# A change to a kernel

A Trainium2 kernel in raw Bass. Each change is traced through the code before it is run; then its result is given, and at the end why.

## The inputs

From the reference program:

~~~python
D_MODEL = 1024
BATCH = 1
SEQ = 256
DEPTH = 2
HEAD_DIM = 64
ROPE_THETA = 10000.0
RET_HEADS = 4
RET_DK = 64
RET_DV = 64
RET_CHUNK = 128
SWA_Q_HEADS = 6
SWA_KV_HEADS = 2
SWA_WINDOW = 128
SWA_BLOCK = 128
MLA_HEADS = 6
MLA_Q_RANK = 384
MLA_KV_RANK = 256
MLA_NOPE = 64
MLA_ROPE = 32
MLA_V = 64
MLA_BLOCK = 128
RET_W = RET_HEADS * RET_DV
SWA_W = SWA_Q_HEADS * HEAD_DIM
MLA_W = MLA_HEADS * MLA_V
D_MIX = RET_W + SWA_W + MLA_W
IN_SIZES = (
    RET_HEADS * RET_DK,
    RET_HEADS * RET_DK,
    RET_W,
    RET_W,
    SWA_Q_HEADS * HEAD_DIM,
    SWA_KV_HEADS * HEAD_DIM,
    SWA_KV_HEADS * HEAD_DIM,
    MLA_Q_RANK,
    MLA_KV_RANK,
    MLA_ROPE,
)
IN_COLS = sum(IN_SIZES)
N_EXPERTS = 16
N_GROUPS = 4
EXPERTS_PER_GROUP = N_EXPERTS // N_GROUPS
TOP_K = 2
D_EXPERT = 256
DEEPNORM_ALPHA = (2 * DEPTH) ** 0.25
DEEPNORM_BETA = (8 * DEPTH) ** -0.25
LN_EPS = 1e-5
RMS_EPS = 1e-6
NEG_INF = -1e30
N_HEADS = 8
N_KV_HEADS = 2
GQA_GROUP = N_HEADS // N_KV_HEADS
def setup_inputs(seed=0):
    out = dict(first_inputs(seed))
    for name, value in second_inputs(seed + 1).items():
        if name != "x":
            out[name + "_2"] = value
    return out
def setup_inputs(seed=0):
    import zlib
    import numpy as np
    out = dict(_drawn_inputs(seed))
    spreads = {}
    factors = {'ret_gn_w': 8.0,
     'swa_sinks': 8.0,
     'mla_q_norm_w': 5.607,
     'mla_kv_norm_w': 5.541,
     'b_gate_2': 8.0,
     'attn_sink_2': 23.925}
    for name, (base, spread) in spreads.items():
        noise = np.random.default_rng([zlib.crc32(name.encode()), seed]).standard_normal(out[name].shape)
        drawn = base * np.exp(spread * noise) if base else spread * noise
        out[name] = __import__('jax').numpy.asarray(drawn.astype(out[name].dtype))
    for name, factor in factors.items():
        out[name] = (out[name] * factor).astype(out[name].dtype)
    return out
~~~

## The kernel

This version passes the check below. Parts that the changes do not touch are left out, as marked.

~~~python
import numpy as np
import concourse.bass as bass
from concourse import mybir
from contextlib import ExitStack
F32 = mybir.dt.float32
F32R = mybir.dt.float32r
I32 = mybir.dt.int32
ACT = mybir.ActivationFunctionType
ALU = mybir.AluOpType
AX = mybir.AxisListType
P = 128
T = 256
NC = T // P
D = 1024
DK = D // P
DEPTH = 2
# ... lines 17 to 117 left out
    for n, (name, signal) in enumerate(jobs):
# ... lines 119 to 126 left out
class Signal:
    def __init__(self, sem, per_layer, first=0):
        self.sem, self.per_layer, self.first = sem, per_layer, first
    def after(self, l, n):
        return l * self.per_layer + (n + self.first)
def program(nc, a, out):
    ctx = ExitStack()
    with ctx:
        def sb(name, shape, dt=F32):
            return ctx.enter_context(nc.sbuf_tensor("sb_" + name, shape, dt))
        def signal(name, per_layer=0, first=0):
            return Signal(ctx.enter_context(nc.semaphore(name)), per_layer, first)
# ... lines 139 to 143 left out
        op_hi = sb("op_hi", [P, DK, T], F32R)
        op_lo = sb("op_lo", [P, DK, T], F32R)
# ... lines 146 to 156 left out
        cur2 = sb("cur2", [P, 28])
# ... lines 158 to 188 left out
        ident = c("ident")
# ... lines 190 to 216 left out
        by_k = lambda t: t.rearrange("p (k q) -> p k q", k=DK)
# ... lines 218 to 227 left out
        xT2 = xg_flat[:, 4096:6144].rearrange("p (k t) -> p k t", k=DK)
# ... lines 229 to 249 left out
        hot = take(32).rearrange("p (c e) -> p c e", c=NC)
        gates = take(32).rearrange("p (c e) -> p c e", c=NC)
        gsum, grec = take(2), take(2)
        slot_of = take(32).rearrange("p (c e) -> p c e", c=NC)
        ss2, rms2, ss_raw1, ss_raw2 = take(2), take(2), take(4), take(4)
        rden = take(16)
        slot_gates = take(PAIRS)
# ... lines 257 to 262 stand in the diff
            return bank[(5, 6, 7, 4, 5, 6, 7, 5)[k]]
        def late_bank(k):
            return bank[(6, 7, 6)[k] if k < 3 else 5]
        x_in = [signal(f"x_in{ch}") for ch in range(NC)]
        ident_in, block_in, block2_in = signal("ident_in"), signal("block_in"), signal("block2_in")
        cols_in, small_in, zero_set, set_up = signal("cols_in"), signal("small_in"), signal("zero_set"), signal("set_up")
        stored = signal("stored")
# ... lines 270 to 275 stand in the diff
            ("x_ready", 4, 2), ("cols", 1, 0), ("cur", 1, 0), ("opT", 8, 0), ("op_hi", 4, 0), ("op_lo", 4, 0),
            ("blk_c0", 5, 0), ("proj", 10, 0), ("ss_raw", 4, 0), ("ssq", 1, 0), ("rstd", 1, 0), ("latT", 3, 0),
            ("lat_hi", 3, 0), ("lat_lo", 3, 0), ("mla_q", 4, 0), ("mla_kv", 8, 0),
            ("sk2", 1, 0), ("mla_rot", 1, 0), ("ret_rot", 1, 0),
            ("job", len(JOBS1), 0), ("copied", 23, 0), ("masked", 12, 0), ("weighted", 4, 0),
            ("mix_hi", 5, 0), ("mix_lo", 5, 0), ("ret_out", 1, 0), ("negm", 4, 0), ("exped", 4, 0),
            ("probs", 4, 0), ("silu_g", 1, 0), ("ret_var", 1, 0), ("ret_rstd", 1, 0), ("ro", 1, 0),
# ... lines 283 to 285 left out
            ("gathered", 2 * DK, 0), ("xg_a", 4, 0), ("xg_d", 12, 0), ("gates", 1, 0), ("slot", PAIRS, 0), ("of_slot", PAIRS, 0),
# ... lines 287 to 289 left out
        ):
            F[name] = signal("f_" + name, n, first)
        G = {}
        for name, n, first in (
            ("x_ready", 12, 2), ("cur", 1, 0), ("opT", 16, 0), ("op_hi", 16, 0), ("op_lo", 16, 0),
# ... lines 295 to 301 left out
        ):
            G[name] = signal("g_" + name, n, first)
        final_ss, final_rstd = signal("final_ss"), signal("final_rstd")
        final_scaled, final_a, final_d = signal("final_scaled"), signal("final_a"), signal("final_d")
# ... lines 306 to 309 left out
        def split_hi(act, raw_count, number, slot, first=HALF, second=HALF, parts=(0, 1)):
            for i, (r, h) in enumerate(halves((raw[slot], whi[slot]), first, second)):
# ... lines 312 to 316 left out
                nc.scalar.activation(h, r, ACT.Copy).then_inc(hi_made.sem, 1)
        def split_lo(dve, number, slot, first=HALF, second=HALF, parts=(0, 1)):
            for i, (r, h, o) in enumerate(halves((raw[slot], whi[slot], wlo[slot]), first, second)):
# ... lines 320 to 327 left out
        def moe_done(engine, l, s, layers_ago=0):
            done = F["done_b" if s % 2 else "done_a"]
            engine.wait_ge(done.sem, done.after(l, s // 2 + 1 - layers_ago * (MOE // 2)))
# ... lines 331 to 341 left out
        def _(sp):
            sp.dma_start(ident, a["constants"][:, 0:P]).then_inc(ident_in.sem, 16)
# ... lines 344 to 368 left out
            for l in range(DEPTH):
# ... lines 370 to 388 left out
                for i, name in enumerate(("ln1_g", "ln1_b")):
                    sp.wait_ge(F["x_ready"].sem, F["x_ready"].after(l, 0))
# ... lines 391 to 408 left out
                expert_slab(BLOCK_SLOT, lambda: sp.wait_ge(F["weighted"].sem, F["weighted"].after(l, RH)))
# ... lines 410 to 416 left out
                expert_slab(XT_SLOT, lambda: sp.wait_ge(F["logit"].sem, F["logit"].after(l, 8)))
                for i, name in enumerate(("ln2_g", "ln2_b")):
                    sp.wait_ge(F["ln1"].sem, F["ln1"].after(l, 4))
# ... lines 420 to 445 left out
            for l in range(DEPTH):
# ... lines 447 to 452 left out
                sp.wait_ge(G["x_ready"].sem, G["x_ready"].after(l, 0))
# ... lines 454 to 465 left out
                if l == DEPTH - 1:
                    sp.wait_ge(G["gate_in"].sem, G["gate_in"].after(l, 8))
# ... lines 468 to 476 left out
        def _(pool):
# ... lines 478 to 491 left out
            for ch in range(NC):
                pool.wait_ge(x_in[ch].sem, 16)
                pool.sem_inc(F["x_ready"].sem, 1)
# ... lines 495 to 517 left out
            for l in range(DEPTH):
                pool.wait_ge(F["ssq"].sem, F["ssq"].after(l, 1))
                nc.gpsimd.tensor_tensor(mla_rstd, ssq, half[:, 0:4], ALU.pow).then_inc(F["rstd"].sem, 1)
                pool.wait_ge(F["proj"].sem, F["proj"].after(l, 6))
# ... lines 522 to 527 left out
                pool.wait_ge(F["mla_q"].sem, F["mla_q"].after(l, 4))
                pool.wait_ge(F["mla_kv"].sem, F["mla_kv"].after(l, 8))
# ... lines 530 to 541 left out
                pool.wait_ge(F["proj"].sem, F["proj"].after(l, 8))
# ... lines 543 to 549 left out
                pool.wait_ge(F["ret_var"].sem, F["ret_var"].after(l, 1))
                nc.gpsimd.tensor_tensor(gn[:, 16:24], gn[:, 8:16], half[:, 0:8], ALU.pow).then_inc(F["ret_rstd"].sem, 1)
                for n in range(4):
                    pool.wait_ge(F["ln_var"].sem, F["ln_var"].after(l, n + 1))
# ... lines 554 to 557 left out
            for ch in range(NC):
                pool.wait_ge(F["x_ready"].sem, F["x_ready"].after(DEPTH, 2 * ch - 2))
                pool.sem_inc(G["x_ready"].sem, 1)
            def rms(l, stage):
                pool.wait_ge(G["ss"].sem, G["ss"].after(l, stage + 1))
                nc.gpsimd.tensor_tensor(rms2, ss2, half[:, 0:2], ALU.pow).then_inc(G["rstd"].sem, 1)
            for l in range(DEPTH):
                rms(l, 0)
                rms(l, 1)
                pool.wait_ge(G["proj"].sem, G["proj"].after(l, 4))
# ... lines 568 to 583 left out
        def _(pe):
            pe.wait_ge(zero_set.sem, 1)
            pe.wait_ge(ident_in.sem, 16)
            def wait(S, name, l, n):
                pe.wait_ge(S[name].sem, S[name].after(l, n))
# ... lines 589 to 595 left out
            def slab(number, slot, n, tiles, dst, opening, closing, c0_signal=None, hi=op_hi, lo=op_lo, before=None, paired=False, first_half=False):
                if not first_half:
                    slab_ready(number)
                for ch in range(NC):
                    for k, t in enumerate(tiles):
                        if before is not None:
                            before(ch, t)
                        if first_half and ch == 0 and k == 0:
                            pe.wait_ge(first_lo.sem, 1)
                        if first_half and ch == 0 and k == 1:
                            pe.wait_ge(lo_made.sem, number * 2 + (1 + 2 * RING))
                        if first_half and ch == 0 and k == len(tiles) // 2:
                            slab_ready(number)
                        tok = slice(ch * P, ch * P + P)
                        w = tile_pair(slot, k) if paired else tile(slot, n, (len(tiles) + 1) // 2, k, 0, n)
                        i = products(dst(ch), hi[:, t, tok], lo[:, t, tok], *w,
                                     opening and k == 0, closing and k == len(tiles) - 1)
# ... lines 613 to 624 stand in the diff
                    nc.tensor.matmul(bank[b][:, 0:n], ident, src, start=True, stop=True)
            def slabs_by_chunk(number, slot, dst, c0_signal, before, paired):
                for ch in range(NC):
                    for s in range(2):
                        at = (slot + s) % RING
                        if ch == 0:
                            slab_ready(number + s)
                        for k in range(4):
                            t = 4 * s + k
                            before(ch, t)
                            tok = slice(ch * P, ch * P + P)
                            w = tile_pair(at, k) if paired else tile(at, 512, 2, k, 0, 512)
                            i = products(dst(ch), op_hi[:, t, tok], op_lo[:, t, tok], *w, t == 0, t == DK - 1)
                        if ch == 1:
                            i.then_inc(slab_done.sem, 1)
                    if ch == 0:
                        i.then_inc(c0_signal.sem, 1)
# ... lines 642 to 644 left out
            def unit_transposes(S, l, before, n):
                pe.wait_ge(S["a"].sem, S["a"].after(l, 2 * n))
                for f in range(2):
                    for ch in range(NC):
                        i = nc.tensor.transpose(bank[AB][:, f * T + ch * P:f * T + ch * P + P], av[:, ch, f * P:f * P + P], ident)
                i.then_inc(S["aT"].sem, 1)
            def unit_down(S, l, number, slot, n, parts, closing=False, hi=act_hi, lo=act_lo, ends=None, done=True, between=None):
                pe.wait_ge(S["a_lo"].sem, S["a_lo"].after(l, n))
                slab_ready(number)
                for m, (ch, nh) in enumerate(parts):
# ... lines 655 to 657 left out
                    for k in range(2):
                        tok = slice(ch * P, ch * P + P)
                        i = products(ybank(ch, nh)[:, :], hi[:, k, tok], lo[:, k, tok],
# ... lines 661 to 673 left out
            def units(S, l, base, per_layer, j0, count, n0, before, parts, between=None, paired=True):
                num = lambda j: slab_number(base, per_layer, l, j)
                if l == 0 and j0 == 0:
                    slabs_by_chunk(num(0), 0, lambda ch: bank[HB + ch][:, :], S["h_c0"], before, paired)
                else:
                    unit_up(num(j0), j0 % RING, S["h_c0"], before, paired)
                open_sums()
                unit_transposes(S, l, 0, n0 + 1)
                with pe.Fori(1, count - 1) as u:
                    j = u * 3 + (j0 - 1)
                    unit_up(num(j), (j0 + 2) % RING, S["h_c0"], None, paired)
                    unit_down(S, l, num(j + 2), (j0 + 4) % RING, u + n0, by_chunk)
                    unit_transposes(S, l, 0, u + (n0 + 1))
                j = j0 + 3 * count - 4
                unit_up(num(j), (j0 + 2) % RING, S["h_c0"], None, paired)
                unit_down(S, l, num(j + 2), (j0 + 4) % RING, n0 + count - 1, by_chunk[0:2], done=False)
                unit_transposes(S, l, 0, n0 + count)
                unit_down(S, l, num(j + 2), (j0 + 4) % RING, n0 + count - 1, by_chunk[2:4])
                unit_down(S, l, num(j + 3), (j0 + 5) % RING, n0 + count, parts, True, last_hi, last_lo, S["y_part"], between=between)
# ... lines 693 to 703 left out
            def transposed_tiles(jobs, tiles):
                for o in range(0, len(tiles), 2):
                    b = jobs.take()
                    for n, view in enumerate(tiles[o:o + 2]):
                        for ch in range(NC):
                            v = view(ch)
                            i = nc.tensor.transpose(b[0:v.shape[1], n * T + ch * P:n * T + ch * P + P], v, ident)
                    jobs.done(i)
            far = []
# ... lines 713 to 729 stand in the diff
                def block1(b, j, before=None, halves=range(2), first_half=False):
                    n = BLOCKS1[b][1]
                    at = 2 * (b % 2)
                    for h in halves:
                        slab(num(j + h), (j + h) % RING, n, range(4 * h, 4 * h + 4), lambda ch: bank[at + ch][:, 0:n],
                             h == 0, h == 1, F["blk_c0"] if h else None, before=before, first_half=first_half and h == 0)
                if l == 0:
# ... lines 737 to 745 stand in the diff
                nc.tensor.transpose(bank[7][:, 0:n], rows_of[:, :], ident[0:n, 0:n]).then_inc(F["cols"].sem, 1)
                wait(F, "proj", l, 4)
                for t in range(5):
                    o = CQ + t * P
                    for ch in range(NC):
                        i = nc.tensor.transpose(bank[4 + t // 2][:, (t % 2) * T + ch * P:(t % 2) * T + ch * P + P], proj[:, ch, o:o + P], ident)
                    if t % 2 or t == 4:
                        i.then_inc(F["latT"].sem, 1)
                block1(2, 4)
                wait(F, "lat_lo", l, 3)
                for h in range(2):
                    slab(num(S1_UQ + h), (S1_UQ + h) % RING, 288, range(3), lambda ch: bank[2 + 4 * h + ch][:, 0:288], True, True, None, lat_hi, lat_lo)
                for h in range(2):
                    slab_ready(num(S1_UKV + h))
# ... lines 760 to 763 left out
                    for ch in range(NC):
                        dst = bank[2 * h + ch][:, 0:384]
                        for k in range(2):
                            tok = slice(ch * P, ch * P + P)
                            i = products(dst, lat_hi[:, 3 + k, tok], lat_lo[:, 3 + k, tok], *tile((S1_UKV + h) % RING, 384, 1, k, 0, 384), k == 0, k == 1)
# ... lines 769 to 774 left out
                block1(3, S1_RQ, halves=(0,))
# ... lines 776 to 781 left out
                def probs_transposed(S, group, s, nseg, nh):
                    wait(S, "probs", l, group + 1)
                    for seg in range(nseg):
                        b = jobs.take()
                        for h in range(nh):
                            i = nc.tensor.transpose(b[:, h * P:h * P + P], s[:, group % 2, h, seg * P:seg * P + P], ident)
                        jobs.done(i)
                def head_outputs(pairs, value, probs, tiles):
                    for o in range(0, len(tiles), 2):
                        b = jobs.take()
                        for n, t in enumerate(tiles[o:o + 2]):
# ... lines 793 to 805 left out
                for qc, kc in ((0, 0), (1, 0), (1, 1)):
                    both = jobs.take(), jobs.take()
                    for n in range(3):
                        for g, b in enumerate(both):
# ... lines 810 to 864 left out
                for tiles, ready in (((2, 3), 2), ((0, 1), 5)):
                    wait(F, "mix_lo", l, ready)
                    for ch in range(NC):
                        for t in tiles:
                            tok = slice(ch * P, ch * P + P)
# ... lines 870 to 872 left out
                for ch in range(NC):
                    for nh in range(2):
                        if ch == 0:
                            slab_ready(num(S1_OUT + 2 + nh))
                        for k in range(4):
                            tok = slice(ch * P, ch * P + P)
# ... lines 879 to 937 left out
                def expert_slabs(s):
                    for n in (s, s + 1):
                        pe.wait_ge(moe_in[n % MOE_RING].sem, moe_in[n % MOE_RING].after(l, 16 * (n // MOE_RING + 1)))
# ... lines 941 to 1023 left out
                def all_turn(p):
                    wait(F, "a", l, p + 1)
                    for e in range(2):
                        for f in range(2):
                            for ch in range(NC):
                                i = nc.tensor.transpose(bank[4 + e][:, f * T + ch * P:f * T + ch * P + P], all_a[:, e, ch, f::2], ident)
# ... lines 1030 to 1066 left out
                def general():
# ... lines 1068 to 1070 left out
                    for n in range(4):
                        ch, h = n // 2, n % 2
                        for j in range(4):
                            i = nc.tensor.transpose(bank[4 + n][:, j * P:j * P + P], of_slab(x[:, ch, :], 4 * h + j), ident)
# ... lines 1075 to 1084 left out
                    pe.sem_inc(F["gathered"].sem, DK)
                    pe.sem_inc(F["slot"].sem, PAIRS)
                    pe.sem_inc(F["y0_a"].sem, PAIRS)
                    pe.sem_inc(F["y0_b"].sem, PAIRS)
                with nc.body(f"usual{l}", valid_engines=[pe.engine]):
                    usual()
                    pe.br(f"joined{l}")
                nc.switch_bb(f"joined{l}")
                far.append((general, branch))
            for l in range(DEPTH):
# ... lines 1095 to 1103 stand in the diff
                        for ch in range(NC):
                            if n == 2 * h:
                                wait(G, "x_ready", l, part + ch + 1)
                            for k in range(2):
                                o = (2 * n + k) * P
                                i = nc.tensor.transpose(bank[banks + n][:, k * T + ch * P:k * T + ch * P + P], x[:, ch, o:o + P], ident)
                        i.then_inc(G["opT"].sem, 1)
                def pairs_ready(n0, banks=None, part=None):
                    def before(ch, t):
                        if ch == 0 and t % 2 == 0:
                            wait(G, "op_lo", l, n0 + t // 2 + 1)
                        if banks is not None and ch == 1 and t == 0:
# ... lines 1116 to 1122 stand in the diff
                units(G, l, BASE2, S2, 0, NU2, 0, first_ready, by_half, lambda: transposes_h(0, TPB, 0))
                def block2(b, j, at, before=None):
                    for h in range(2):
                        slab(num(j + h), (j + h) % RING, 512, range(4 * h, 4 * h + 4), lambda ch: bank[at + ch][:, :],
                             h == 0, h == 1, G["q_c0"] if h else None, before=before)
                block2(0, S2_Q, 0, pairs_ready(4, TPB, 2))
                slab(num(S2_KV), S2_KV % RING, 256, range(8), lambda ch: bank[2 + ch][:, 0:256], True, True, G["q_c0"])
# ... lines 1130 to 1135 left out
                def scores2(*segs):
                    for qc, kc in segs:
                        both = jobs.take(), jobs.take()
                        for n in range(4):
                            for g, b in enumerate(both):
# ... lines 1141 to 1161 left out
                def probs2(g):
                    wait(G, "probs", l, g + 1)
                    for seg in range(4):
                        b = jobs.take()
                        for n in range(4):
                            i = nc.tensor.transpose(b[:, n * P:n * P + P], s2[:, g, n, seg * P:seg * P + P], ident)
# ... lines 1168 to 1181 left out
                pool_branch = lambda nh: slab(num(S2_BR + nh), (S2_BR + nh) % RING, 512, range(4), lambda ch: ybank(ch, nh)[:, :], True, True,
# ... lines 1183 to 1211 left out
                def z_ready(ch, t):
                    if t % 4 == 0:
                        wait(G, "op_lo", l, 8 + 2 * (t // 4) + ch + 1)
# ... lines 1215 to 1237 left out
        def _(act):
            def wait(S, name, l, n):
                act.wait_ge(S[name].sem, S[name].after(l, n))
# ... lines 1241 to 1245 left out
            def units_hi(S, l, base, per_layer, j0, count, n0, col, more=True):
                num = lambda j: slab_number(base, per_layer, l, j)
# ... lines 1248 to 1251 left out
                def silu(u, last_slab, chunks=range(NC)):
                    for ch in chunks:
# ... lines 1254 to 1257 left out
                        nc.scalar.activation(sg[:, ch, :], bank[HB + ch][:, 0:FE], ACT.Silu,
                                             scale=1.0 if col is None else col(ch)).then_inc(S["sg"].sem, 1)
# ... lines 1260 to 1263 left out
                def hi_part(n, to=act_hi):
                    wait(S, "aT", l, n)
                    nc.scalar.activation(to.rearrange("p f t -> p (f t)"), bank[AB][:, :], ACT.Copy).then_inc(S["a_hi"].sem, 1)
# ... lines 1267 to 1279 left out
            def operand_hi_c(S, l, n0, banks, order=((0, 0), (0, 1), (1, 0), (1, 1)), hi=op_hi):
                for n, (ch, h) in enumerate(order):
                    wait(S, "opT", l, n0 + n + 1)
                    nc.scalar.activation(hi[:, 4 * h:4 * h + 4, ch * P:ch * P + P], bank[banks + 2 * ch + h][:, :].rearrange("p (k t) -> p k t", k=4),
                                         ACT.Copy).then_inc(S["op_hi"].sem, 1)
            for l in range(DEPTH):
                def block_out(b, j):
                    c0, n = BLOCKS1[b]
                    at = 2 * (b % 2)
                    for ch in range(NC):
                        if ch == 0:
                            wait(F, "blk_c0", l, b + 1)
                        else:
                            act.wait_ge(slab_done.sem, slab_number(0, S1, l, j + 1) + 1 + RING)
                        nc.scalar.activation(proj[:, ch, c0:c0 + n], bank[at + ch][:, 0:n], ACT.Copy).then_inc(F["proj"].sem, 1)
                def copies(dst, n0, count0):
                    for n, (d, rows, width) in enumerate(dst):
                        wait(F, "job", l, n0 + n + 1)
                        nc.scalar.activation(d, bank[4 + (n0 + n) % 4][0:rows, 0:width], ACT.Copy).then_inc(F["copied"].sem, 1)
# ... lines 1299 to 1318 left out
                if l == 0:
                    act.wait_ge(slab_done.sem, 1)
                    act.wait_ge(raw_in[0][0].sem, 16)
                    for h, made in enumerate((first_hi, hi_made)):
                        tile_of = slice(512 * h, 512 * h + 512)
                        nc.scalar.activation(whi[0][:, tile_of], raw[0][:, tile_of], ACT.Copy).then_inc(made.sem, 1)
# ... lines 1325 to 1352 left out
                for h in range(2):
                    act.wait_ge(slab_done.sem, slab_number(0, S1, l, S1_UQ + h) + 1 + RING)
                    for ch in range(NC):
                        nc.scalar.activation(proj[:, ch, MQ + 288 * h:MQ + 288 * h + 288], bank[2 + 4 * h + ch][:, 0:288], ACT.Copy,
                                             scale=mla_rstd[:, ch:ch + 1]).then_inc(F["mla_q"].sem, 1)
                    hi1(l, 9 + h)
                act.wait_ge(slab_done.sem, slab_number(0, S1, l, S1_UKV + 1) + 1 + RING)
                for h in (1, 0):
                    for ch in range(NC):
# ... lines 1362 to 1364 left out
                        for d, s in ((kd, kv[:, :, 0:MN]), (vd, kv[:, :, MN:128])):
                            nc.scalar.activation(d, s, ACT.Copy, scale=mla_rstd[:, 2 + ch:3 + ch]).then_inc(F["mla_kv"].sem, 1)
# ... lines 1367 to 1375 left out
                for n, h in enumerate(MLA_ORDER):
                    wait(F, "job", l, AT1["T_mla"] + n + 1)
                    nc.scalar.activation(mla_t[0:MD, h:h + MH + 1:MH, :], bank[4 + (AT1["T_mla"] + n) % 4][0:MD, :].rearrange("p (n t) -> p n t", n=2),
                                         ACT.Copy).then_inc(F["copied"].sem, 1)
# ... lines 1380 to 1395 left out
                def routing_out(n):
                    wait(F, "opT", l, 4 + n + 1)
                    ch, h = n // 2, n % 2
                    nc.scalar.activation(xT[:, 4 * h:4 * h + 4, ch * P:ch * P + P], bank[4 + n][:, :].rearrange("p (k t) -> p k t", k=4),
                                         ACT.Copy).then_inc(F["xT_a"].sem, 1)
                def logit_out(ch):
                    wait(F, "logit", l, 4 * ch + 4)
                    nc.scalar.activation(logits_t[:, ch, :], bank[4 + 2 * ch][:, 0:P], ACT.Copy).then_inc(F["logit_out"].sem, 1)
                def token_hi(ch):
                    nc.scalar.activation(tiles_of(xs_hi[:, ch, :, :]), by_slab(x[:, ch, :]), ACT.Copy).then_inc(F["xs_hi"].sem, 1)
# ... lines 1406 to 1416 left out
                for k in range(0, DK, 2):
                    wait(F, "gathered", l, k + 1)
                    nc.scalar.activation(xg[:, 0, k, :], gather_bank(k)[:, :], ACT.Copy).then_inc(F["xg_a"].sem, 1)
# ... lines 1420 to 1426 left out
                def down_hi(p, nh):
# ... lines 1428 to 1433 left out
                    nc.scalar.activation(pair_y[p][0][:, 512 * nh:512 * nh + 512], bank[6 + nh][:, :], ACT.Copy).then_inc(F["y_hi"].sem, 1)
                with act.If(size > CAP):
                    for n in range(4):
                        wait(F, "turned", l, n + 1)
                        ch, h = n // 2, n % 2
                        nc.scalar.activation(xT2[:, 4 * h:4 * h + 4, ch * P:ch * P + P], bank[4 + n][:, :].rearrange("p (k t) -> p k t", k=4),
                                             ACT.Copy).then_inc(F["xT2"].sem, 1)
# ... lines 1441 to 1450 left out
                with act.Else():
                    act.sem_inc(F["xT2"].sem, 4)
                    for p in range(PAIRS):
# ... lines 1454 to 1458 left out
                        for e, r in enumerate((slice(0, CAP), slice(CAP, P))):
                            nc.scalar.activation(slot_gates[r, p:p + 1], bank[5][r, T + e:T + e + 1], ACT.Copy)
                        nc.scalar.activation(of_slot[p], bank[5][:, 0:T], ACT.Copy).then_inc(F["of_slot"].sem, 1)
# ... lines 1462 to 1467 left out
            for l in range(DEPTH):
                def squares(stage):
                    for ch in range(NC):
                        act.drain()
                        if stage == 0:
                            wait(G, "x_ready", l, 0)
                        nc.scalar.activation(proj[:, ch, GA:GA + D], x[:, ch, :], ACT.Square, accum_out=ss_raw2[:, ch:ch + 1]).then_inc(G["ss_raw"].sem, 1)
                def operand_hi_k(stage, banks=TPB):
                    for n in range(4):
                        wait(G, "opT", l, (0, 4, 12)[stage] + n + 1)
                        for k in range(2):
                            t = 2 * n + k
                            i = nc.scalar.activation(op_hi[:, t, :], bank[banks + n][:, k * T:k * T + T], ACT.Copy,
                                                     scale=cur2[:, 8 * stage + t:8 * stage + t + 1])
                        i.then_inc(G["op_hi"].sem, 1)
                def column(ch):
                    return rms2[:, ch:ch + 1]
                wait(G, "cur", l, 1)
                if l == 0:
                    for n in range(4):
                        wait(G, "opT", l, n + 1)
# ... lines 1489 to 1495 stand in the diff
                squares(0)
                moe_done(act, DEPTH, last_use(WHI_SLOT[2]), 1)
                hi2(l, 2)
                wait(G, "rstd", l, 1)
                units_hi(G, l, BASE2, S2, 0, NU2, 0, column)
                operand_hi_k(1)
# ... lines 1502 to 1505 left out
                def block_out(b, j, c0, n, at):
                    for ch in range(NC):
# ... lines 1508 to 1511 left out
                        nc.scalar.activation(proj[:, ch, c0:c0 + n], bank[at + ch][:, 0:n], ACT.Copy, scale=column(ch)).then_inc(G["proj"].sem, 1)
                def copies(dst, n0):
                    for n, (d, width) in enumerate(dst):
                        wait(G, "job", l, n0 + n + 1)
                        nc.scalar.activation(d, bank[4 + (n0 + n) % 4][:, 0:width], ACT.Copy).then_inc(G["copied"].sem, 1)
# ... lines 1517 to 1545 left out
                for n in range(2):
                    job = AT2["mixed"] + n
                    wait(G, "job", l, job + 1)
                    for k in range(2):
                        t = 2 * n + k
                        i = nc.scalar.activation(lat_hi[:, t, :], bank[4 + job % 4][:, k * T:k * T + T], ACT.Copy, scale=cur2[:, 24 + t:25 + t])
# ... lines 1552 to 1558 left out
                for n in range(2):
                    job = AT2["o"] + n
                    wait(G, "job", l, job + 1)
                    nc.scalar.activation(op_hi[:, 2 * n:2 * n + 2, :].rearrange("p k t -> p (k t)"), bank[4 + job % 4][:, :], ACT.Copy).then_inc(G["mix_hi"].sem, 1)
# ... lines 1563 to 1580 left out
            def square(part, ch, o, n, to):
                act.wait_ge(G["x_ready"].sem, G["x_ready"].after(DEPTH - 1, 8 + part))
# ... lines 1583 to 1587 left out
            for ch, nh in ((0, 0), (1, 1)):
# ... lines 1589 to 1591 left out
                nc.scalar.activation(v, v, ACT.Copy, scale=rms2[:, ch:ch + 1]).then_inc(final_a.sem, 1)
        @block.vector
        def _(dve):
            tt, ts, stt = nc.vector.tensor_tensor, nc.vector.tensor_scalar, nc.vector.scalar_tensor_tensor
            def wait(S, name, l, n):
                dve.wait_ge(S[name].sem, S[name].after(l, n))
# ... lines 1598 to 1603 left out
            def units_lo(S, l, base, per_layer, j0, count, n0, col):
                def ahead(j_fixed, u, parts=(0, 1)):
                    split_lo(dve, l * per_layer + u * 3 + (base + j_fixed), j_fixed % RING, parts=parts)
                def activations(u, chunks=range(NC)):
                    for ch in chunks:
                        wait(S, "sg", l, u * 2 + (2 * n0 + ch + 1))
                        stt(out=av[:, ch, :], in0=bank[HB + ch][:, FE:2 * FE], scalar=col(u, ch), in1=sg[:, ch, :],
# ... lines 1611 to 1629 left out
                lo_part(n0 + count, last_lo, last_hi)
                return lambda j_fixed: ahead(j_fixed, count - 1)
            def operand_lo_c(S, l, n0, banks, order=((0, 0), (0, 1), (1, 0), (1, 1)), hi=op_hi, lo=op_lo):
                for n, (ch, h) in enumerate(order):
                    wait(S, "op_hi", l, n0 + n + 1)
                    part = (slice(None), slice(4 * h, 4 * h + 4), slice(ch * P, ch * P + P))
                    tt(lo[part], bank[banks + 2 * ch + h][:, :].rearrange("p (k t) -> p k t", k=4), hi[part].bitcast(F32),
# ... lines 1637 to 1647 stand in the diff
            def layer_columns(l, vectors, cur, row):
                at = 0
                for _, n in vectors:
                    i = nc.vector.tensor_copy(cur[:, at:at + n], cols[:, bass.ds(l * n + row, n)])
                    at, row = at + n, row + DEPTH * n
                return i
            for l in range(DEPTH):
                if l == 0:
                    for h, (made, lo) in enumerate(((first_hi, first_lo), (hi_made, lo_made))):
# ... lines 1657 to 1659 left out
                        operand_lo_c(F, l, h, TPB, ((0, h),))
                    lo1(0, 0, (1,))
                operand_lo_c(F, l, 2, TPB, ((1, 0), (1, 1)))
# ... lines 1663 to 1670 left out
                if l == DEPTH - 1:
                    layer_columns(0, VECTORS2, cur2, 7 * DEPTH).then_inc(G["cur"].sem, 1)
# ... lines 1673 to 1678 left out
                for n, tiles in enumerate(((0, 1), (2, 3), (4,))):
                    wait(F, "lat_hi", l, n + 1)
                    for t in tiles:
                        i = stt(out=lat_lo[:, t, :], in0=bank[4 + n][:, (t % 2) * T:(t % 2) * T + T], scalar=cur1[:, t:t + 1],
# ... lines 1683 to 1686 left out
                def mask(group, n, seg, scale, name):
                    wait(F, "job", l, n + 1)
                    m = c(name).unsqueeze(1).to_broadcast([P, 3, P])
                    stt(out=s1[:, group % 2, :, seg * P:seg * P + P], in0=bank[4 + n % 4][:, 0:384].rearrange("p (h n) -> p h n", h=3),
                        scalar=scale, in1=m, op0=ALU.mult, op1=ALU.add).then_inc(F["masked"].sem, 1)
# ... lines 1692 to 1866 left out
                def late_out(k):
                    wait(F, "gathered", l, DK + k + 1)
# ... lines 1869 to 1879 left out
                with dve.If(size > CAP):
# ... lines 1881 to 1891 left out
                    dve.sem_inc(F["xg_d"].sem, DK)
# ... lines 1893 to 1921 left out
                layer_norm(2, lambda ch, nh: wait(F, "y", l, 2 * ch + nh + 1), "x_ready", next_lo)
            for l in range(DEPTH):
                if l > 0:
                    layer_columns(l, VECTORS2, cur2, 7 * DEPTH).then_inc(G["cur"].sem, 1)
                ts(nsink[:, 0:16].rearrange("p (c h) -> p c h", c=NC), sinks2[:, bass.ds(l, 1), :].to_broadcast([P, NC, AH]),
                   -1.0, None, ALU.mult)
                def operand_lo_k(stage, banks=TPB, tiles=range(4)):
                    for n in tiles:
                        wait(G, "op_hi", l, (0, 4, 12)[stage] + n + 1)
# ... lines 1931 to 1934 left out
                        i.then_inc(G["op_lo"].sem, 1)
# ... lines 1936 to 1938 left out
                def ffn_residual(run, last_slab, order, parts):
                    for m in parts:
# ... lines 1941 to 1946 left out
                        stt(out=v, in0=ybank(ch, nh)[:, :], scalar=0.5, in1=v, op0=ALU.mult, op1=ALU.add).then_inc(G["x_ready"].sem, 1)
                by_chunk, by_half = ((0, 0), (0, 1), (1, 0), (1, 1)), ((0, 0), (1, 0), (0, 1), (1, 1))
                column = lambda u, ch: rms2[:, ch:ch + 1]
                num = lambda j: slab_number(BASE2, S2, l, j)
# ... lines 1951 to 2034 left out
                for n in range(2):
# ... lines 2036 to 2038 left out
                    tt(flat(op_lo), bank[4 + job % 4][:, :], flat(op_hi).bitcast(F32), ALU.subtract).then_inc(G["mix_lo"].sem, 1)
# ... lines 2040 to 2071 left out
                def out_residual(nh, ch):
# ... lines 2073 to 2077 left out
                    tt(v, bank[4 + 2 * ch + nh][:, :], v, ALU.add).then_inc(G["x_ready"].sem, 1)
# ... lines 2079 to 2100 left out
            def squared(n):
                dve.wait_ge(G["ss_raw"].sem, G["ss_raw"].after(DEPTH, n))
# ... lines 2103 to 2114 left out
            stt(out=ss2[:, 1:2], in0=ss_raw2[:, 2:3], scalar=1.0 / D, in1=ss2[:, 1:2], op0=ALU.mult, op1=ALU.add).then_inc(final_ss.sem, 1)
# ... lines 2116 to 2135 left out
~~~

## The check

Each version is built for the chip and then run in the instruction-level simulator with its race detector on. The run must end, and the outputs must be finite and agree with the reference within bounds. A version can fail by a data race, a semaphore race, a deadlock, NaN or inf, wrong values, a read of memory that it has not written, or a refusal by the build. The simulator fills memory that was never written with NaN and refuses most reads of bytes that still belong to an earlier tile. The race detector takes semaphore waits and drains, with what follows from them, as order. Queue order serves between TensorE's matmuls and transposes, except in the row-tile case below; on another engine it does not order a compute instruction's write after an earlier compute instruction's read, whatever the distance. It also counts as data races, when nothing orders them, two engines on one PSUM bank and 32-partition quadrant, reads included; two matmuls from different row tiles of one tiling mode into one bank and quadrant; and two Pool instructions in which different Q7 cores both read or both write the same 16 partitions, the cores being counted from each operand's start partition. A wait on an engine's compute instruction covers its earlier compute instructions. Most reads of SBUF or PSUM bytes last written under another tensor's name are refused, padding included.

## Change 1, to the kernel above

~~~diff
--- before.py
+++ after.py
@@ -257,6 +257,8 @@
         bank = [ctx.enter_context(nc.psum_tensor(f"bank{i}", [P, 512], F32)) for i in range(8)]
         TPB = 4
         HB, AB = 4, 6
+        def by_quarter(ch, h, k):
+            return bank[(6, 7, 0, 1)[2 * h + k // 2]][:, (k % 2) * P:(k % 2) * P + P]
         def ybank(ch, n):
             return bank[2 * ch + n]
         def gather_bank(k):
@@ -270,6 +272,7 @@
         raw_in = [[signal(f"raw_in{i}_{half}") for half in range(2)] for i in range(RING)]
         hi_made, lo_made, slab_done = signal("hi_made"), signal("lo_made"), signal("slab_done")
         first_hi, first_lo = signal("first_hi"), signal("first_lo")
+        part_hi, part_lo = signal("part_hi"), signal("part_lo")
         moe_in = [signal(f"moe_in{i}", 16 * moe_uses(i)) for i in range(MOE_RING)]
         F = {}
         for name, n, first in (
@@ -613,12 +616,12 @@
                     if ch == 0 and c0_signal is not None:
                         i.then_inc(c0_signal.sem, 1)
                 i.then_inc(slab_done.sem, 1)
-            def transposes_c(S, ch, ready):
-                for h in range(2):
+            def transposes_c(S, ch, ready, place=lambda ch, h, k: bank[TPB + 2 * ch + h][:, k * P:k * P + P], halves_of=range(2)):
+                for h in halves_of:
                     ready(h)
                     for k in range(4):
                         o = (4 * h + k) * P
-                        i = nc.tensor.transpose(bank[TPB + 2 * ch + h][:, k * P:k * P + P], x[:, ch, o:o + P], ident)
+                        i = nc.tensor.transpose(place(ch, h, k), x[:, ch, o:o + P], ident)
                     i.then_inc(S["opT"].sem, 1)
             def kept_busy(times, n, src, b=TPB):
                 for _ in range(times):
@@ -713,17 +716,18 @@
             for l in range(DEPTH):
                 jobs = Jobs(F, l, RELEASE1)
                 num = lambda j: slab_number(0, S1, l, j)
-                def x_transposed(ch):
+                def x_transposed(ch, halves_of=range(2)):
                     def ready(h):
                         if l > 0:
                             wait(F, "x_ready", l, 2 * ch + h - 3)
                         elif h == 0:
                             pe.wait_ge(x_in[ch].sem, 16)
-                    transposes_c(F, ch, ready)
-                def x_ready(turn):
+                    transposes_c(F, ch, ready, halves_of=halves_of)
+                def x_ready(*turns):
                     def before(ch, t):
-                        if (ch, t) == turn:
-                            x_transposed(1)
+                        for h, turn in enumerate(turns):
+                            if (ch, t) == turn:
+                                x_transposed(1, (h,))
                         if t % 4 == 0:
                             wait(F, "op_lo", l, 2 * ch + t // 4 + 1)
                     return before
@@ -737,9 +741,9 @@
                     kept_busy(5, P, ident)
                 x_transposed(0)
                 if l == 0:
-                    block1(0, 0, x_ready((0, 2)), first_half=True)
+                    block1(0, 0, x_ready((0, 2), (0, 2)), first_half=True)
                 else:
-                    slabs_by_chunk(num(0), 0, lambda ch: bank[ch][:, :], F["blk_c0"], x_ready((0, DK - 1)), False)
+                    slabs_by_chunk(num(0), 0, lambda ch: bank[ch][:, :], F["blk_c0"], x_ready((0, DK - 2), (0, DK - 1)), False)
                 block1(1, 2)
                 pe.wait_ge(cols_in.sem, 16 * (len(VECTORS1) + len(VECTORS2)))
                 n = 35 * DEPTH
@@ -1095,9 +1099,11 @@
                 jobs = Jobs(G, l, RELEASE2)
                 num = lambda j: slab_number(BASE2, S2, l, j)
                 def normed_ready(ch, t):
-                    if (ch, t) == (0, DK - 1):
-                        transposes_c(G, 1, lambda h: wait(F, "x_ready", DEPTH, h - 1))
+                    if (ch, t) in ((0, DK - 1), (1, 0)):
+                        transposes_c(G, 1, lambda h: wait(F, "x_ready", DEPTH, h - 1), by_quarter, (ch,))
                     if t % 4 == 0:
+                        pe.wait_ge(part_lo.sem, 2 * ch + t // 4 + 1)
+                    if t % 4 == 2:
                         wait(G, "op_lo", l, 2 * ch + t // 4 + 1)
                 def transposes_h(h, banks, part):
                     for n in (2 * h, 2 * h + 1):
@@ -1116,7 +1122,8 @@
                             transposes_h(1, banks, part)
                     return before
                 if l == 0:
-                    transposes_c(G, 0, lambda h: wait(F, "x_ready", DEPTH, h - 3))
+                    transposes_c(G, 0, lambda h: wait(F, "x_ready", DEPTH, h - 3), by_quarter)
+                    kept_busy(2, P, ident, 5)
                     first_ready = normed_ready
                 else:
                     first_ready = pairs_ready(0, TPB, -2)
@@ -1489,7 +1496,9 @@
                         ch, h = n // 2, n % 2
                         for k in range(4):
                             t = 4 * h + k
-                            i = nc.scalar.activation(op_hi[:, t, ch * P:ch * P + P], bank[TPB + n][:, k * P:k * P + P], ACT.Copy, scale=cur2[:, t:t + 1])
+                            i = nc.scalar.activation(op_hi[:, t, ch * P:ch * P + P], by_quarter(ch, h, k), ACT.Copy, scale=cur2[:, t:t + 1])
+                            if k == 1:
+                                i.then_inc(part_hi.sem, 1)
                         i.then_inc(G["op_hi"].sem, 1)
                 else:
                     operand_hi_k(0)
@@ -1637,11 +1646,15 @@
                        ALU.subtract).then_inc(S["op_lo"].sem, 1)
             def scaled_lo(ch, halves_of=range(2)):
                 for h in halves_of:
-                    dve.wait_ge(G["op_hi"].sem, G["op_hi"].after(0, 2 * ch + h + 1))
+                    dve.wait_ge(part_hi.sem, 2 * ch + h + 1)
                     for k in range(4):
+                        if k == 2:
+                            dve.wait_ge(G["op_hi"].sem, G["op_hi"].after(0, 2 * ch + h + 1))
                         t, tok = 4 * h + k, slice(ch * P, ch * P + P)
-                        i = stt(out=op_lo[:, t, tok], in0=bank[TPB + 2 * ch + h][:, k * P:k * P + P], scalar=cur2[:, t:t + 1],
+                        i = stt(out=op_lo[:, t, tok], in0=by_quarter(ch, h, k), scalar=cur2[:, t:t + 1],
                                 in1=op_hi[:, t, tok].bitcast(F32), op0=ALU.mult, op1=ALU.subtract)
+                        if k == 1:
+                            i.then_inc(part_lo.sem, 1)
                     i.then_inc(G["op_lo"].sem, 1)
             def row_max(dst, src):
                 nc.vector.tensor_reduce(dst, src, axis=AX.X, op=ALU.max, negate=True)
~~~

### Trace

1. Hunks in order.
 - `by_quarter(ch, h, k)`: banks 6, 7, 0, 1 by `2*h + k//2`, 128 columns at `(k%2)*P`; `ch` is unused.
 - New semaphores `part_hi`, `part_lo`.
 - `transposes_c` gains `place` and `halves_of`; the default place is the old one, banks 4 to 7.
 - `x_transposed(ch, halves_of)` and `x_ready(*turns)`: one turn per half.
 - First-slab calls: turns (0,2),(0,2) for layer 0; (0,6),(0,7) otherwise.
 - `normed_ready`: chunk 1 transposes split over (0,7) and (1,0) into `by_quarter`; new `part_lo` waits, with the `op_lo` wait moved to t%4==2.
 - Second program, l == 0: chunk 0 transposes into `by_quarter`, then `kept_busy(2, P, ident, 5)` on bank 5.
 - ACT: reads `by_quarter`, increments `part_hi` at k==1.
 - DVE `scaled_lo`: waits `part_hi`, then `op_hi` at k==2; increments `part_lo` at k==1.

2. Layer 0 of the first program. `block1(0, 0, x_ready((0, 2), (0, 2)), first_half=True)`: at (0,2) the loop runs h=0, then h=1, calling `x_transposed(1, (0,))` and `(1, (1,))`. In `ready`, h=0 takes `pe.wait_ge(x_in[ch].sem, 16)`; h=1 takes none but follows on the same queue. The second half slab has tiles 4 to 7 and never meets (0,2) again. The banks are 6 and 7 by the default `place`, and two `opT` increments result. This is the old sequence exactly.

3. Layer 1 of the first program. Chunk 1 half 0 now goes at (0,6), waiting `x_ready.after(1, -1)` = 4+2-1 = 5; half 1 goes at (0,7), waiting 6. Bank 6 is written one tile earlier. Could anything still use bank 6 then? Values 3 to 6 are layer 0's four normalised parts, each behind the y sums that consumed the pair outputs copied from `bank[6 + nh]`. PE has also passed `op_lo` 2 at t=4. A deadlock would need product (0,6) to feed x_ready 5, and it does not. Closed.

4. When are the new banks free for the second program's chunk 0? `x_ready` has first=2 and 4 per layer, so `after(2, n)` = 10+n. The waits `h - 3` give 7 for h=0 and 8 for h=1. Layer 1 raises it to 7 and 8 for chunk 0's halves, then 9 and 10 for chunk 1's.
 - h=1 writes banks 0 and 1, which are `ybank(0,0)` and `ybank(0,1)`. The closing layer norm waits y at `2 * ch + nh + 1` and must consume both y halves of chunk 0 before chunk 0 can be normalised. A wait on 8 covers those reads.
 - h=0 writes banks 6 and 7 after 7. The old code wrote them only after 9. Their earlier use is `bank[6 + nh]`, copied by `... then_inc(F["y_hi"].sem, 1)` and its low part. The y sums are products of those copies, and normalising chunk 0 needs both its complete y halves, so the order follows through PE. The general branch's lines are partly left out, but its y likewise precedes x_ready 7.
 - Chunk 1's sums stay in banks 2 and 3, which no new write touches.

5. `kept_busy(2, P, ident, 5)` writes bank 5, columns 0:128, with start and stop. The old code transposed half 1 of chunk 0 into bank 5 after the same wait on 8, so earlier readers are ordered as before. Afterwards bank 5 belongs to chunk 1's `bank[HB + ch]`, opened at t=0 by the same engine; the Trainium skill has PSUM writes of TensorE landing in issue order. `ident` was waited for at the start of the PE program. No engine reads bank 5 between. Closed.

6. The two chunks share addresses. Question: does chunk 1 overwrite chunk 0 too soon? On PE, chunk 0 runs t=0 (`part_lo` 1), t=2 (`op_lo` 1), t=4 (`part_lo` 2), t=6 (`op_lo` 2), and at t=7 `transposes_c(..., by_quarter, (0,))` writes banks 6 and 7. `op_lo` 2 is DVE's last chunk 0 read, in bank 1, and it follows `op_hi` 2, ACT's last chunk 0 read. Both readers are therefore finished with all four banks. At (1,0), half 1 goes to banks 0 and 1 under the same cover. The x waits there are 9 and 10.

7. Cross-engine bank use within one half. ACT does k=0,1 in bank 6, increments `part_hi`, then k=2,3 in bank 7. DVE waits `part_hi` 1, reads bank 6 for k=0,1, and at k==2 waits `op_hi` 1 before bank 7. So DVE enters a bank only after ACT has left it. Half 1 repeats this in banks 0 and 1. For chunk 1, ACT waits opT 3, which follows `op_lo` 2 on PE, so ACT cannot enter bank 6 while DVE is in bank 1 or 7 of chunk 0. PE's own half 1 writes (0 and 1) meet ACT only in 6 and 7. The skill's PSUM rule, ordering by bank × quadrant, holds throughout.

8. Counts. `part_hi` reaches 1, 2, 3, 4 from ACT only, n = 2*ch+h. `part_lo` likewise comes from DVE only, with `op_lo` on the k=3 instruction. PE asks for `part_lo` 1, 2, 3, 4 and `op_lo` 1, 2, 3, 4 at (0,0),(0,2),(0,4),(0,6),(1,0)...(1,6). Both signals serve only layer 0 of the second program, so an unscaled value is right.

9. Operand data. Products at t=0,1 read `op_lo` tiles 0 and 1, finished by `part_lo` 1, and `op_hi` tiles 0 and 1, finished by `part_hi` 1, which DVE waited for. Tiles 2 and 3 follow `op_lo` 1. For t=4,5 and 6,7 the same holds with 2, and chunk 1 with 3 and 4. Every product has written operands.

10. Deadlock question. `scaled_lo` is also placed by the layer norm's `next_lo`, whose placement is left out. For chunk 0, half 0 DVE needs only PE's h=0 transposes (x_ready 7); half 1 needs 8. Those demands are as before, since opT is still incremented per half. For chunk 1, half 0 needs 9 plus `op_lo` 2, and half 1 needs 10; the old form asked for `op_lo` 2 first as well. The new `part_lo` 3 wait comes after the half 1 transposes are issued, which depend on nothing later on DVE than x_ready 10. No cycle appears.

11. After the first slab. `open_sums()` and the down products take `ybank` 0 to 3, and `unit_transposes` takes bank 6. PE passed `op_lo` 4 at (1,6), so DVE and, through it, ACT have finished with banks 0, 1, 6 and 7. The body of `open_sums` is left out, but banks 0 and 1 already held old y data there, so it could not rely on their contents.

12. Legality and space. The transposes put four [128,128] fp32 results into two banks, inside 512 columns. DVE's `stt` has one PSUM input and SBUF for the rest. No SBUF is added. Two semaphores are added to a hardware count of 256; the full total cannot be formed from the visible lines.

13. Weighing. No fault was found. The riskiest new access is chunk 1 half 0 overwriting banks 6 and 7 at (0,7); the moved `wait(G, "op_lo", l, 2 * ch + t // 4 + 1)` at (0,6) closes it. Next is banks 0 and 1 at x_ready 8, closed by the layer norm consuming both y halves first. Residual doubt lies in the hidden layer norm and general branch. The forecast is a pass.

Verdict before the run: it passes the check (chance of passing: 85 in 100).

### Result

The version passed the check. It also gave the right result on a Trainium2 chip.

## Why change 1 passed

A near version failed with a data race:

~~~text
PsumBankConflict: PSUM bank conflict (core 0): DVE READ(bank6) and the earlier Activation READ(bank6) both use PSUM bank 6, partitions 0-31, and nothing orders them: the earlier instruction is Activation instruction #383 and engine DVE is only synchronized with Activation instructions through #381.
Prior Instruction I-8520 : ACT Activation out=[dt.float32r@sb_op_hi_set+768:[[2048, 128], [1, 128]]] in=[dt.float32@bank6_set+384:[[512, 128], [1, 128]], 0, dt.float32@sb_cur2_set+3:[[28, 128], [1, 1]], 0] func=ActivationFunctionType.Copy  update:S[g_op_hi]++1
[cut]
~~~

From that version to this one (the hunks that bear on the fault; 3 others are left out):

~~~diff
--- before.py
+++ after.py
@@ -258,5 +258,6 @@
         TPB = 4
         HB, AB = 4, 6
-        TURN2 = (6, 7, 0, 1)
+        def by_quarter(ch, h, k):
+            return bank[(6, 7, 0, 1)[2 * h + k // 2]][:, (k % 2) * P:(k % 2) * P + P]
         def ybank(ch, n):
             return bank[2 * ch + n]
@@ -1496,5 +1497,5 @@
                         for k in range(4):
                             t = 4 * h + k
-                            i = nc.scalar.activation(op_hi[:, t, ch * P:ch * P + P], bank[TURN2[n]][:, k * P:k * P + P], ACT.Copy, scale=cur2[:, t:t + 1])
+                            i = nc.scalar.activation(op_hi[:, t, ch * P:ch * P + P], by_quarter(ch, h, k), ACT.Copy, scale=cur2[:, t:t + 1])
                             if k == 1:
                                 i.then_inc(part_hi.sem, 1)
@@ -1651,5 +1652,5 @@
                             dve.wait_ge(G["op_hi"].sem, G["op_hi"].after(0, 2 * ch + h + 1))
                         t, tok = 4 * h + k, slice(ch * P, ch * P + P)
-                        i = stt(out=op_lo[:, t, tok], in0=bank[TURN2[2 * ch + h]][:, k * P:k * P + P], scalar=cur2[:, t:t + 1],
+                        i = stt(out=op_lo[:, t, tok], in0=by_quarter(ch, h, k), scalar=cur2[:, t:t + 1],
                                 in1=op_hi[:, t, tok].bitcast(F32), op0=ALU.mult, op1=ALU.subtract)
                         if k == 1:
~~~

The early handover inside a half was the easiest thing to break. ACT increments `part_hi` after k=1 and goes straight on to k=2 and k=3, while DVE, past `dve.wait_ge(part_hi.sem, 2 * ch + h + 1)`, reads k=0 and k=1. Nothing orders those two stretches. They are safe because `bank[(6, 7, 0, 1)[2 * h + k // 2]]` puts k=0,1 and k=2,3 in different banks: 6 and 7 for half 0, 0 and 1 for half 1. At k=2 DVE waits for `op_hi`, so it enters the second bank after ACT has left it.

The near version used `bank[TURN2[2 * ch + h]]`, one bank per half. Its message shows ACT #383 reading bank6 at column 384 with `cur2` entry 3, which is k=3 of chunk 0, half 0. DVE was synchronized only through #381, likely k=1, so its conflicting read is likely k=0 or k=1.

The deciding rule is in the message and on the Trainium skill's PSUM page: two engines on one bank and quadrant conflict, two reads included, even at disjoint columns.

Reuse of the four banks for chunk 1 holds because PE waits for `op_lo` 2 at (0,6), before the transposes at (0,7).

The trace in hindsight. Step 7 decided it: DVE's k=0,1 reads and ACT's k=2,3 reads fall in different banks, with `op_hi` awaited before the second. Step 6 closed the reuse of the banks for chunk 1. The recounted waits stand: 5 and 6 in step 3, and 7, 8, 9, 10 in step 4. Step 4 leaned on the left-out layer norm and general branch, step 10 on the unseen placement of `scaled_lo`, and step 11 on the left-out body of `open_sums`. The pass settles those doubts for the run made in the simulator; the right result on the chip is separate evidence.

To carry over. When a PSUM hand-over between two engines is split so that the consumer starts while the producer is still reading, check that the remaining reads lie in another bank (or quadrant), since disjoint columns of one bank still conflict.
